# A change to a kernel

A Trainium2 kernel in Tile for eight cores. Each change is traced through the code before it is run; then its result is given, and at the end why.

## The inputs

From the reference program:

~~~python
D_MODEL = 1024
BATCH = 1
SEQ = 2048
DEPTH = 1
NORM_EPS = 1e-6
D_MIX = 2 * D_MODEL
GLA_HEADS = 4
GLA_DK = D_MODEL // (2 * GLA_HEADS)
GLA_DV = D_MODEL // GLA_HEADS
GLA_KEY = GLA_HEADS * GLA_DK
GLA_VAL = GLA_HEADS * GLA_DV
GLA_GATE_RANK = 16
GLA_TAU = 16.0
GLA_CHUNK = 64
SSD_INNER = D_MIX - GLA_VAL
SSD_HEAD_DIM = 64
SSD_HEADS = SSD_INNER // SSD_HEAD_DIM
SSD_GROUPS = 2
SSD_STATE = 128
SSD_CONV = 4
SSD_CHUNK = 128
SSD_CONV_DIM = SSD_INNER + 2 * SSD_GROUPS * SSD_STATE
PROJ_SIZES = (GLA_KEY, GLA_KEY, GLA_VAL, GLA_VAL, GLA_GATE_RANK,
              SSD_INNER, SSD_CONV_DIM, SSD_HEADS)
D_PROJ = sum(PROJ_SIZES)
PROJ_SPLITS = tuple(sum(PROJ_SIZES[:i + 1]) for i in range(len(PROJ_SIZES) - 1))
kernel_name = "hybrid_gla_ssd_parallel_heads"
_drawn_inputs = setup_float32
def setup_float32(seed: int = 0) -> dict:
    key = jax.random.key(0)
    ks = jax.random.split(key, 20)
    f32 = jnp.float32
    nrm = lambda k, shape, s: jax.random.normal(k, shape, f32) * s
    dt0 = jnp.exp(jax.random.uniform(ks[10], (DEPTH, SSD_HEADS), f32,
                                     np.log(1e-3).astype(np.float32), np.log(1e-1).astype(np.float32)))
    return {
        "x": nrm(ks[0], (BATCH, SEQ, D_MODEL), 1.0),
        "c": nrm(ks[1], (BATCH, D_MODEL), 1.0),
        "ada_w": nrm(ks[2], (DEPTH, D_MODEL, 3 * D_MODEL), D_MODEL ** -0.5),
        "ada_b": nrm(ks[3], (DEPTH, 3 * D_MODEL), 0.01),
        "pre_norm_w": 1.0 + nrm(ks[4], (DEPTH, D_MODEL), 0.1),
        "w_in": nrm(ks[5], (DEPTH, D_MODEL, D_PROJ), D_MODEL ** -0.5),
        "gla_gate_w2": nrm(ks[6], (DEPTH, GLA_GATE_RANK, GLA_KEY), GLA_GATE_RANK ** -0.5),
        "gla_gate_b": nrm(ks[7], (DEPTH, GLA_KEY), 0.1),
        "gla_norm_w": 1.0 + nrm(ks[8], (DEPTH, GLA_DV), 0.1),
        "conv_w": nrm(ks[9], (DEPTH, SSD_CONV, SSD_CONV_DIM), SSD_CONV ** -0.5),
        "conv_b": nrm(ks[11], (DEPTH, SSD_CONV_DIM), 0.01),
        "dt_bias": dt0 + jnp.log(-jnp.expm1(-dt0)),
        "a_log": jnp.log(jax.random.uniform(ks[12], (DEPTH, SSD_HEADS), f32, 1.0, 16.0)),
        "d_skip": 1.0 + nrm(ks[13], (DEPTH, SSD_HEADS), 0.1),
        "ssd_norm_w": 1.0 + nrm(ks[14], (DEPTH, SSD_INNER), 0.1),
        "w_out": nrm(ks[15], (DEPTH, D_MIX, D_MODEL), D_MIX ** -0.5),
        "post_norm_w": 1.0 + nrm(ks[16], (DEPTH, D_MODEL), 0.1),
    }
def setup_float32(seed=0):
    import zlib
    import numpy as np
    out = dict(_drawn_inputs(seed))
    spreads = {}
    factors = {'ada_b': 4.112, 'conv_b': 8.0, 'd_skip': 20.717}
    for name, (base, spread) in spreads.items():
        noise = np.random.default_rng([zlib.crc32(name.encode()), seed]).standard_normal(out[name].shape)
        drawn = base * np.exp(spread * noise) if base else spread * noise
        out[name] = __import__('jax').numpy.asarray(drawn.astype(out[name].dtype))
    for name, factor in factors.items():
        out[name] = (out[name] * factor).astype(out[name].dtype)
    return out
def setup_inputs():
    return {k: jnp.asarray(v).astype(jnp.bfloat16) for k, v in setup_float32(0).items()}
~~~

## The kernel

This version passes the check below. Lines that stand in the diff are not repeated here, as marked.

~~~python
# ... lines 1 to 3 stand in the diff
from concourse import mybir
BF = mybir.dt.bfloat16
F32 = mybir.dt.float32
ACT = mybir.ActivationFunctionType
OP = mybir.AluOpType
ALL = [list(range(8))]
R8 = ("core_a", "core_b", "hbm")
EPS = 1e-6
DM = 1024
C_Q, C_K, C_V, C_G, C_GL, C_Z, C_X, C_B, C_C, C_DT = 0, 512, 1024, 2048, 3072, 3088, 4112, 5136, 5392, 5648
def input_shard_spec():
    return {"ada_w": (None, None, R8), "ada_b": (None, R8)}
def kernel(tc, ins, outs):
    nc = tc.nc
    V, S, G, T, SY = nc.vector, nc.scalar, nc.gpsimd, nc.tensor, nc.sync
    out = outs[0][:, :, :]
    ins = {k: v[tuple(slice(None) for _ in v.shape)] for k, v in ins.items()}
    pid = nc.partition_id()
    tri = np.zeros((128, 4, 128), np.float32)
    tri[:, 0] = np.eye(128)
# ... lines 24 to 35 stand in the diff
        W2 = es.enter_context(tc.sbuf_pool(name="work", bufs=4))
        PA = es.enter_context(tc.psum_pool(name="pa", bufs=5))
        PB = es.enter_context(tc.psum_pool(name="pb", bufs=3))
        def sb(shape, dt, name, tag=None):
            return P.tile(shape, dt, name=name, tag=tag or name)
        def pa():
            return PA.tile([128, 512], F32, name="pa", tag="pa")
        def pb(dt=F32):
# ... lines 44 to 132 stand in the diff
        amine = sb([1, 384], F32, "amine")
        V.tensor_tensor(amine[:], pada[0:1, 0:384], adab[:], op=OP.add)
        aall = sb([8, 384], F32, "aall")
        with tc.collective(replica_groups=ALL, shared_outs=[aall[:]], sems=1) as cc:
# ... lines 137 to 176 stand in the diff
        for c in range(2):
            for k in range(8):
                o, i = hT[:, k, 4 + 128 * c:132 + 128 * c], pxt[c][:, 128 * k:128 * k + 128]
                if k % 2:
                    V.tensor_scalar(o, i, sc[:, 0, k:k + 1], sc[:, 1, k:k + 1], op0=OP.mult, op1=OP.add)
                else:
                    S.activation(o, i, ACT.Identity, scale=sc[:, 0, k:k + 1], bias=sc[:, 1, k:k + 1])
        th = sb([128, 8, 4], F32, "th")
        V.tensor_tensor(th[:], pxh[:], sc[:, 2, :].unsqueeze(2).to_broadcast([128, 8, 4]), op=OP.mult)
        V.tensor_tensor(hT[:, :, 0:4], th[:], sc[:, 3, :].unsqueeze(2).to_broadcast([128, 8, 4]), op=OP.add)
        def projT(o, w, j, m=128, lo=4):
            for k in range(8):
                T.matmul(o, w[:, k, j:j + m], hT[:, k, lo:260], start=(k == 0), stop=(k == 7))
        pg = pb()
        projT(pg[0:16, 0:256], w_gl, 0, 16)
        glT = sb([16, 256], BF, "glT")
        V.tensor_copy(glT[:], pg[0:16, 0:256])
        pd = pb()
        for c in range(2):
            for k in range(8):
                T.matmul(pd[:, 16 * c:16 * c + 16], hT[:, k, 4 + 128 * c:132 + 128 * c], w_dt[:, k, :], start=(k == 0), stop=(k == 7))
        zb = sb([128, 4, 256], F32, "zb", "ta")
        for hp in range(2):
            p = pa()
            for h2 in range(2):
                h = 2 * hp + h2
                T.matmul(p[:, 256 * h2:256 * h2 + 256], w2[:, 128 * h:128 * h + 128], glT[:], start=True, stop=True)
            for h2 in range(2):
                h = 2 * hp + h2
                V.tensor_scalar_add(zb[:, h, :], p[:, 256 * h2:256 * h2 + 256], pcol("gla_gate_b", h))
        zb2 = zb[:].rearrange("p h t -> p (h t)")
        az = sb([128, 1024], F32, "az", "tb")
        V.scalar_tensor_tensor(az[:], zb2, -1.0, zb2, op0=OP.mult, op1=OP.min)
        S.activation(az[:], az[:], ACT.Exp)
        S.activation(az[:], az[:], ACT.Ln, bias=1.0)
        V.scalar_tensor_tensor(az[:], zb2, 0.0, az[:], op0=OP.min, op1=OP.subtract)
        bc = sb([128, 8, 128], F32, "bc", "tc")
        V.tensor_tensor_scan(bc[:].rearrange("p a b -> p (a b)"), msk[:].rearrange("p a b -> p (a b)"), az[:], 0.0, op0=OP.mult, op1=OP.add)
        bm = sb([128, 8], F32, "bm")
        V.tensor_copy(bm[:], bc[:, :, 63])
        V.tensor_tensor(bc[:], bc[:], bm[:].unsqueeze(2).to_broadcast([128, 8, 128]), op=OP.subtract)
        eq = sb([128, 4, 256], F32, "eq")
        ek = sb([128, 4, 256], F32, "ek", "te")
        bc2 = bc[:].rearrange("p (h c) t -> p h (c t)", h=4)
        S.activation(eq[:], bc2, ACT.Exp, scale=1.0 / 16)
        S.activation(ek[:], bc2, ACT.Exp, scale=-1.0 / 16)
        fde = sb([128, 3, 8], F32, "fde")
        S.activation(fde[:, 0, :], bm[:], ACT.Exp, scale=1.0 / 16)
        S.activation(fde[:, 1, :], bc[:, :, 127], ACT.Exp, scale=1.0 / 16)
        V.tensor_tensor(fde[:, 2, :], fde[:, 0, :], fde[:, 1, :], op=OP.mult)
        fv = fde[:].rearrange("p x (h c) -> p x h c", c=2)
        mf = sb([128, 4, 4], F32, "mf")
        V.tensor_tensor(mf[:, 0, :], fv[:, 1, :, 0], fv[:, 0, :, 1], op=OP.mult)
        V.tensor_tensor(mf[:, 1, :], fv[:, 1, :, 0], fv[:, 2, :, 1], op=OP.mult)
        V.tensor_tensor(mf[:, 2, :], fv[:, 2, :, 0], fv[:, 0, :, 1], op=OP.mult)
        V.tensor_tensor(mf[:, 3, :], fv[:, 2, :, 0], fv[:, 2, :, 1], op=OP.mult)
        send = sb([128, 8, 264], BF, "send")
        V.memset(send[:], 0.0)
        dx = sb([128, 2, 16], F32, "dx")
        V.tensor_tensor(dx[:], pd[:, 0:32].rearrange("p (c h) -> p c h", c=2), dtb[:].unsqueeze(1).to_broadcast([128, 2, 16]), op=OP.add)
        da = sb([128, 2, 16], F32, "da")
        V.scalar_tensor_tensor(da[:], dx[:], -1.0, dx[:], op0=OP.mult, op1=OP.min)
        S.activation(da[:], da[:], ACT.Exp)
        S.activation(da[:], da[:], ACT.Ln, bias=1.0)
        dt = sb([128, 2, 16], F32, "dt")
        V.scalar_tensor_tensor(dt[:], dx[:], 0.0, da[:], op0=OP.max, op1=OP.add)
        A = sb([128, 16], F32, "A")
        S.activation(A[:], alog[:], ACT.Exp)
        af = sb([128, 2, 16], F32, "af")
        V.scalar_tensor_tensor(af[:], dt[:], -1.0, A[:].unsqueeze(1).to_broadcast([128, 2, 16]), op0=OP.mult, op1=OP.mult)
        ab = sb([128, 2, 16], BF, "ab")
        V.tensor_copy(ab[:], af[:])
        pe = pb()
        ab2 = ab[:].rearrange("p c h -> p (c h)")
        T.matmul(pe[:, 0:32], trils, ab2, start=True, stop=True)
        T.matmul(pe[:, 32:64], ones, ab2, start=True, stop=True)
        dec = sb([128, 2, 2, 16], F32, "dec")
        S.activation(dec[:].rearrange("p a c h -> p (a c h)"), pe[:, 0:64], ACT.Exp)
        wx = sb([128, 3, 16], F32, "wx")
        V.tensor_tensor(wx[:, 0:2, :], dt[:], dec[:, 0], op=OP.mult)
        V.tensor_tensor(wx[:, 2, :], wx[:, 0, :], dec[:, 1, 1], op=OP.mult)
        sd = sb([128, 8, 3], F32, "sd")
        V.tensor_copy(sd[:, :, 0:1].rearrange("p (h v) o -> p h (v o)", v=2), mf[:, 3, :].unsqueeze(2).to_broadcast([128, 4, 2]))
# ... lines 260 to 291 stand in the diff
            for c in range(2):
# ... lines 293 to 299 stand in the diff
                for h2 in range(2):
                    h = 2 * hp + h2
                    T.matmul(p[:, 256 * h2:256 * h2 + 256], kr[:, h, c, :], vr[:, c, 256 * h:256 * h + 256], start=True, stop=True)
                for h2 in range(2):
                    h = 2 * hp + h2
                    pp = p[:, 256 * h2:256 * h2 + 256]
                    if c == 0:
                        V.tensor_scalar_mul(kvf[:, h, :], pp, mf[:, 0, h:h + 1])
# ... lines 308 to 326 stand in the diff
            for g in range(2):
                T.transpose(p[:, (2 * c + g) * 128:(2 * c + g) * 128 + 128], xc[:, 8 + g, 128 * c:128 * c + 128], ident)
        S.copy(br[:].rearrange("p c g n -> p (c g n)"), p[:, 0:512])
        xrow = sb([128, 2, 1024], BF, "xrow")
        for c in range(2):
            p = pb(BF)
            for b in range(8):
                T.transpose(p[:, 128 * b:128 * b + 128], xc[:, b, 128 * c:128 * c + 128], ident)
            S.copy(xrow[:, c, :], p[:])
        xv = xrow[:].rearrange("p c (h d) -> p c h d", d=64)
        xe = sb([128, 3, 16, 64], BF, "xe", "tg")
        xd = sb([128, 2, 16, 64], BF, "xd")
        def bc64(a):
            return a.unsqueeze(2).to_broadcast([128, 16, 64])
# ... lines 341 to 347 stand in the diff
            T.matmul(p[:], br[:, 0, g, :], xe[:, 0, 8 * g:8 * g + 8, :].rearrange("p h d -> p (h d)"), start=True, stop=True)
            S.copy(st0[:, 8 * g:8 * g + 8, :].rearrange("p h d -> p (h d)"), p[:])
            p = pb()
# ... lines 351 to 357 stand in the diff
            cc.wait_inc(rs, inc, acquire=[recv[:]])
        rd = sb([128, 8, 3], F32, "rd")
# ... lines 360 to 376 stand in the diff
            cc.wait_inc(rs, inc, acquire=[sin[:]])
        qd = sb([128, 4, 256], BF, "qd")
        for hp in range(2):
            p = pa()
            for h2 in range(2):
                projT(p[:, 256 * h2:256 * h2 + 256], w_q, 128 * (2 * hp + h2))
            V.scalar_tensor_tensor(qd[:, 2 * hp:2 * hp + 2, :], p[:].rearrange("p (h t) -> p h t", h=2), 128.0 ** -0.5, eq[:, 2 * hp:2 * hp + 2, :], op0=OP.mult, op1=OP.mult)
        at = sb([128, 2, 4, 128], BF, "at")
        for c in range(2):
            p = pb()
# ... lines 387 to 394 stand in the diff
            for g in range(2):
                T.matmul(p[:, (2 * c + g) * 128:(2 * c + g) * 128 + 128], xc[:, 8 + g, 128 * c:128 * c + 128], xc[:, 10 + g, 128 * c:128 * c + 128], start=True, stop=True)
        V.tensor_tensor(cbm[:].rearrange("p c g t -> p (c g) t"), p[:].rearrange("p (x t) -> p x t", x=4), triu.unsqueeze(1).to_broadcast([128, 4, 128]), op=OP.mult)
        for c in range(2):
            for g in range(2):
                V.tensor_tensor(dm[:, c, 8 * g:8 * g + 8, :], dm[:, c, 8 * g:8 * g + 8, :], cbm[:, c, g, :].unsqueeze(1).to_broadcast([128, 8, 128]), op=OP.mult)
                V.tensor_tensor(eb[:, c, 8 * g:8 * g + 8, :], eb[:, c, 8 * g:8 * g + 8, :], xc[:, 10 + g, 128 * c:128 * c + 128].unsqueeze(1).to_broadcast([128, 8, 128]), op=OP.mult)
        gs = sb([128, 8, 256], BF, "gs", "ta")
        zs = sb([128, 8, 256], BF, "zs", "tb")
        for w, d in ((w_g, gs), (w_z, zs)):
            for b in range(4):
# ... lines 406 to 436 stand in the diff
                    h = 2 * hp + h2
                    sx = (s0, s1)[c]
                    for vb in range(2):
                        o = p[:, (2 * h2 + vb) * 128:(2 * h2 + vb) * 128 + 128]
                        T.matmul(o, vr[:, c, 256 * h + 128 * vb:256 * h + 128 * vb + 128], at[:, c, h, :], start=True, stop=False)
                        T.matmul(o, sx[:, h, vb, :], qd[:, h, cs], start=False, stop=True)
                sq = W2.tile([128, 512], BF, name="sq", tag="w1")
                S.activation(sq[:], p[:], ACT.Square)
                for h2 in range(2):
                    h = 2 * hp + h2
                    for vb in range(2):
                        T.matmul(ss_[:, 128 * h:128 * h + 128], ones, sq[:, (2 * h2 + vb) * 128:(2 * h2 + vb) * 128 + 128], start=(vb == 0), stop=(vb == 1))
                pv = p[:].rearrange("p (h v t) -> p h v t", h=2, v=2)
                gv = gs[:].rearrange("p (h v) t -> p h v t", v=2)
                for vb in range(2):
                    V.scalar_tensor_tensor(to[:, 2 * hp:2 * hp + 2, vb, :], pv[:, :, vb, :], pcol("gla_norm_w", vb), gv[:, 2 * hp:2 * hp + 2, vb, cs], op0=OP.mult, op1=OP.mult)
            rg = W2.tile([128, 4, 128], F32, name="rg", tag="rg", bufs=2)
            rsqrt(rg[:].rearrange("p h t -> p (h t)"), ss_[:], 1.0 / 256)
# ... lines 455 to 461 stand in the diff
                    for t2 in range(2):
                        h = 8 * g + 2 * b + t2
                        o = p[64 * t2:64 * t2 + 64, 128 * b:128 * b + 128]
                        sl = (sin[:, h // 2, 128 + 64 * t2:192 + 64 * t2], ssd1[:, h // 2, 64 * t2:64 * t2 + 64])[c]
                        T.matmul(o, xd[:, c, h, :], dm[:, c, h, :], start=True, stop=False)
                        T.matmul(o, sl, eb[:, c, h, :], start=False, stop=True)
                yt = W2.tile([128, 4, 128], BF, name="yt", tag="w1")
                for b in range(4):
                    V.scalar_tensor_tensor(yt[:, b, :], xc[:, 4 * g + b, cs], dcol[:, 4 * g + b:4 * g + b + 1], p[:, 128 * b:128 * b + 128], op0=OP.mult, op1=OP.add)
                V.tensor_tensor(y2[:, 4 * g:4 * g + 4, :], yt[:], zs[:, 4 * g:4 * g + 4, cs], op=OP.mult)
                sq = W2.tile([128, 512], BF, name="sq", tag="w1")
                S.activation(sq[:], y2[:, 4 * g:4 * g + 4, :].rearrange("p a t -> p (a t)"), ACT.Square)
                for b in range(4):
                    T.matmul(ss_[:, 128 * g:128 * g + 128], ones, sq[:, 128 * b:128 * b + 128], start=(b == 0), stop=(b == 3))
            rg = W2.tile([128, 2, 128], F32, name="rgs", tag="w1")
# ... lines 477 to 501 stand in the diff
                cc.wait_inc(rs, inc, acquire=[hd])
            ov = out[0].rearrange("(r c p) d -> c p r d", c=2, p=128)
            SY.dma_start(out=ov[c], in_=hd)
~~~

## The check

Each version is built for the chip and then run in the instruction-level simulator with its race detector on. The run must end, and the outputs must be finite and agree with the reference within bounds. A version can fail by a data race, a semaphore race, a deadlock, NaN or inf, wrong values, a read of memory that it has not written, or a refusal by the build. The simulator fills memory that was never written with NaN and refuses most reads of bytes that still belong to an earlier tile. Tile gives a tile its slot at its first write; tiles of one tag take their slots in the order in which the code first writes them, while other ready work may be reordered; a deadlock over slots is found when the kernel is built.

## Change 1, to the kernel above

~~~diff
--- before.py
+++ after.py
@@ -1,3 +1,4 @@
+import ml_dtypes
 import numpy as np
 import concourse.bass as bass
 import concourse.tile as tile
@@ -24,12 +25,15 @@
     tri[:, 1] = np.triu(np.ones((128, 128)))
     tri[:, 2] = np.tril(np.ones((128, 128)), -1)
     tri[:, 3] = 1.0
-    c_tri = nc.inline_tensor(tri.reshape(128, 512), name="c_tri")
+    c_tri = nc.inline_tensor(tri.reshape(128, 512).astype(ml_dtypes.bfloat16), name="c_tri")
+    sel = np.zeros((8, 4, 128), np.float32)
+    sel[:, 3, 0:8] = np.eye(8)
+    for i in range(3):
+        sel[5 + i, i, :] = 1.0
+    c_sel = nc.inline_tensor(sel.reshape(8, 512), name="c_sel")
     flg = np.ones((8, 128), np.float32)
     flg[0] = 0.0
     c_flag = nc.inline_tensor(flg, name="c_flag")
-    smask = np.ones((1024,), np.float32)
-    smask[::128] = 0.0
     from contextlib import ExitStack
     with ExitStack() as es:
         P = es.enter_context(tc.sbuf_pool(name="main", bufs=1))
@@ -44,89 +48,79 @@
             return PB.tile([128, 512 if dt == F32 else 1024], dt, name="pb", tag="pb")
         def dma(o, i):
             return SY.dma_start(out=o, in_=i)
-        prow = sb([96, 128], BF, "prow")
+        crow = sb([8, 128], BF, "crow")
+        dma(crow[:], ins["c"][0].rearrange("(b p) -> b p", p=128))
+        adaw = sb([128, 8, 384], BF, "adaw", "tg")
+        dma(adaw[:], ins["ada_w"][0].rearrange("(k p) n -> p k n", p=128))
+        cb = sb([128, 4, 128], BF, "cb")
+        S.dma_start(out=cb[:], in_=c_tri[:, :].rearrange("p (a b) -> p a b", a=4))
+        xr = sb([128, 2, DM], BF, "xr")
+        xh = W2.tile([4, DM], BF, name="xh", tag="w2", bufs=3)
+        S.dma_start(out=xr[:], in_=ins["x"][0, bass.ds(pid * 256, 256), :].rearrange("(c p) d -> p c d", p=128))
+        S.dma_start(out=xh[:], in_=ins["x"][0, bass.ds((pid * 256 + 2044) % 2048, 4), :])
+        adab = sb([1, 384], BF, "adab")
+        dma(adab[:], ins["ada_b"])
+        sels = sb([8, 4, 128], F32, "sels")
+        S.dma_start(out=sels[:], in_=c_sel[:, :].rearrange("p (a b) -> p a b", a=4))
+        flag = sb([128, 1], F32, "flag")
+        S.dma_start(out=flag[:], in_=c_flag[bass.ds(pid, 1), :].rearrange("a p -> p a"))
+        prow = sb([88, 128], BF, "prow")
         r = 0
         offs = {}
-        for nm, n in (("c", 8), ("pre_norm_w", 8), ("gla_gate_b", 4), ("gla_norm_w", 2), ("conv_w", 48), ("conv_b", 12), ("ssd_norm_w", 8)):
+        for nm, n in (("pre_norm_w", 8), ("conv_w", 48), ("conv_b", 12), ("gla_gate_b", 4), ("gla_norm_w", 2), ("ssd_norm_w", 8)):
             src = ins[nm][0]
             if nm == "conv_w":
                 src = src.rearrange("a (b p) -> (a b) p", p=128)
             else:
                 src = src.rearrange("(b p) -> b p", p=128)
-            SY.dma_start(out=prow[r:r + n, :], in_=src)
+            G.dma_start(out=prow[r:r + n, :], in_=src)
             offs[nm] = r
             r += n
         NR = r
-        adaw = sb([128, 8, 384], BF, "adaw", "tg")
-        dma(adaw[:], ins["ada_w"][0].rearrange("(k p) n -> p k n", p=128))
-        adab = sb([1, 384], BF, "adab")
-        dma(adab[:], ins["ada_b"])
-        xr = sb([128, 2, DM], BF, "xr")
-        xh = W2.tile([4, DM], BF, name="xh", tag="w2")
-        SY.dma_start(out=xr[:], in_=ins["x"][0, bass.ds(pid * 256, 256), :].rearrange("(c p) d -> p c d", p=128))
-        SY.dma_start(out=xh[:], in_=ins["x"][0, bass.ds((pid * 256 + 2044) % 2048, 4), :])
-        cons = W2.tile([128, 4, 128], F32, name="cons", tag="w2")
-        S.dma_start(out=cons[:], in_=c_tri[:, :].rearrange("p (a b) -> p a b", a=4))
-        flag = sb([128, 1], F32, "flag")
-        S.dma_start(out=flag[:], in_=c_flag[bass.ds(pid, 1), :].rearrange("a p -> p a"))
+        w2 = sb([16, 512], BF, "w2")
+        dma(w2[:], ins["gla_gate_w2"][0])
         dtb = sb([128, 16], BF, "dtb")
-        S.dma_start(out=dtb[:], in_=ins["dt_bias"].to_broadcast([128, 16]))
+        dma(dtb[:], ins["dt_bias"].to_broadcast([128, 16]))
         alog = sb([128, 16], BF, "alog")
-        S.dma_start(out=alog[:], in_=ins["a_log"].to_broadcast([128, 16]))
-        pnw = sb([128, DM], BF, "pnw")
-        S.dma_start(out=pnw[:], in_=ins["post_norm_w"].to_broadcast([128, DM]))
-        dcol = sb([128, 8], BF, "dcol")
-        dsk = ins["d_skip"].rearrange("a (b t) -> t (a b)", t=2)
-        for t2 in range(2):
-            S.dma_start(out=dcol[64 * t2:64 * t2 + 64, :], in_=dsk[t2:t2 + 1, :].to_broadcast([64, 8]))
-        w2 = sb([16, 512], BF, "w2")
-        S.dma_start(out=w2[:], in_=ins["gla_gate_w2"][0])
+        dma(alog[:], ins["a_log"].to_broadcast([128, 16]))
         win = ins["w_in"][0].rearrange("(k p) n -> p k n", p=128)
-        def wload(c0, n, name, tag=None):
-            t = sb([128, 8, n], BF, name, tag)
-            dma(t[:], win[:, :, c0:c0 + n])
-            return t
-        w_gl = wload(C_GL, 16, "w_gl")
-        w_dt = wload(C_DT, 16, "w_dt")
-        w_k = wload(C_K, 512, "w_k")
-        w_v = [wload(C_V + 512 * i, 512, f"w_v{i}") for i in range(2)]
-        w_b = wload(C_B, 256, "w_b")
-        w_x = [wload(C_X + 512 * i, 512, f"w_x{i}") for i in range(2)]
-        w_q = wload(C_Q, 512, "w_q")
-        w_c = wload(C_C, 256, "w_c")
-        w_g = [wload(C_G + 512 * i, 512, f"w_g{i}") for i in range(2)]
-        w_z = [wload(C_Z + 512 * i, 512, f"w_z{i}", ("w_k", "w_v0")[i]) for i in range(2)]
-        w_o = []
-        for i in range(4):
-            t = sb([128, 4, DM], BF, f"w_o{i}", ("w_v1", "w_x0", "w_x1", "w_q")[i])
-            dma(t[:], ins["w_out"][0].rearrange("(k p) n -> p k n", p=128)[:, 4 * i:4 * i + 4, :])
-            w_o.append(t)
-        cb = sb([128, 4, 128], BF, "cb")
-        V.tensor_copy(cb[:], cons[:])
-        id8 = sb([8, 8], F32, "id8")
-        V.tensor_copy(id8[:], cons[0:8, 0, 0:8])
+        wout = ins["w_out"][0].rearrange("(k p) n -> p k n", p=128)
+        def wload(t, c0, n, o=0):
+            dma(t[:, :, o:o + n], win[:, :, c0:c0 + n])
+        w_gl = sb([128, 8, 16], BF, "w_gl")
+        w_dt = sb([128, 8, 16], BF, "w_dt")
+        w_v = sb([128, 8, 1024], BF, "w_v")
+        w_x = sb([128, 8, 1024], BF, "w_x")
+        w_b = sb([128, 8, 256], BF, "w_b")
+        w_c = sb([128, 8, 256], BF, "w_c")
+        w_k = sb([128, 8, 512], BF, "w_k")
+        w_q = sb([128, 8, 512], BF, "w_q")
+        w_g = sb([128, 8, 1024], BF, "w_g")
+        wload(w_gl, C_GL, 16)
+        wload(w_dt, C_DT, 16)
+        wload(w_v, C_V, 512)
+        wload(w_b, C_B, 256)
         ident, triu, trils, ones = (cb[:, i, :] for i in range(4))
+        id8 = sels[:, 3, 0:8]
         epsd = sb([128, 1], F32, "epsd")
         V.memset(epsd[:], EPS)
-        msk = W2.tile([128, 8, 128], BF, name="msk", tag="w2")
+        msk = W2.tile([128, 8, 128], BF, name="msk", tag="w2", bufs=3)
         V.memset(msk[:], 1.0)
         V.memset(msk[:, :, 0:1], 0.0)
         S.preload_act_table_set("natural_log_exp_and_others")
         def rsqrt(o, i, scale):
             S.activation(o, i, ACT.Ln, bias=epsd[0:i.shape[0], :], scale=scale)
             S.activation(o, o, ACT.Exp, scale=-0.5)
-        pt = pb(BF)
-        T.transpose(pt[:, 0:NR], prow[0:NR, :], ident[0:NR, 0:NR])
-        par = sb([128, NR], F32, "par")
-        V.tensor_copy(par[:], pt[:, 0:NR])
-        def pcol(nm, i):
-            return par[:, offs[nm] + i:offs[nm] + i + 1]
+        pc = pb(BF)
+        T.transpose(pc[:, 0:8], crow[:], ident[0:8, 0:8])
+        ccol = sb([128, 8], F32, "ccol")
+        V.tensor_copy(ccol[:], pc[:, 0:8])
         ce = sb([128, 8], F32, "ce")
-        S.activation(ce[:], par[:, 0:8], ACT.Exp, scale=-1.0)
+        S.activation(ce[:], ccol[:], ACT.Exp, scale=-1.0)
         V.tensor_scalar_add(ce[:], ce[:], 1.0)
         V.reciprocal(ce[:], ce[:])
         cact = sb([128, 8], BF, "cact")
-        V.tensor_tensor(cact[:], ce[:], par[:, 0:8], op=OP.mult)
+        V.tensor_tensor(cact[:], ce[:], ccol[:], op=OP.mult)
         pada = pb()
         for k in range(8):
             T.matmul(pada[0:1, 0:384], cact[:, k:k + 1], adaw[:, k, :], start=(k == 0), stop=(k == 7))
@@ -137,40 +131,75 @@
             (rs,) = cc.sems
             inc = cc.remote_dma_broadcast_einops(aall[:], amine[:], remote_sem=rs, repeat="R p f -> S (R p) f")
             cc.wait_inc(rs, inc, acquire=[aall[:]])
-        agd = nc.dram_tensor("agd", [8, 384], F32)
-        S.dma_start(out=agd[:, :], in_=aall[:])
+        V.tensor_copy(w_v[0:1, 0, 512:513], aall[0:1, 0:1])
+        wload(w_v, C_V + 512, 512, 512)
+        wload(w_x, C_X, 512)
+        wload(w_x, C_X + 512, 512, 512)
+        wload(w_k, C_K, 512)
+        wload(w_q, C_Q, 512)
+        wload(w_c, C_C, 256)
+        wload(w_g, C_G, 512)
+        wload(w_g, C_G + 512, 512, 512)
+        dcol = sb([128, 8], BF, "dcol")
+        dsk = ins["d_skip"].rearrange("a (b t) -> t (a b)", t=2)
+        for t2 in range(2):
+            dma(dcol[64 * t2:64 * t2 + 64, :], dsk[t2:t2 + 1, :].to_broadcast([64, 8]))
+        pnw = sb([128, DM], BF, "pnw")
+        dma(pnw[:], ins["post_norm_w"].to_broadcast([128, DM]))
+        w_z = sb([128, 8, 1024], BF, "w_z", "w_v")
+        wload(w_z, C_Z, 512)
+        wload(w_z, C_Z + 512, 512, 512)
+        w_o = []
+        for i, (tag, n) in enumerate((("w_x", 8), ("w_k", 4), ("w_q", 4))):
+            t = sb([128, n, DM], BF, f"w_o{i}", tag)
+            for j in range(0, n, 4):
+                b = len(w_o)
+                dma(t[:, j:j + 4, :], wout[:, b:b + 4, :])
+                w_o += [(t, j + q) for q in range(4)]
+        def wo(b):
+            t, j = w_o[b]
+            return t[:, j, :]
         ss = sb([128, 3], F32, "ss")
         V.memset(ss[:], 1.0)
-        junk = W2.tile([128, DM], BF, name="junk", tag="w2")
-        for c in range(2):
-            junk = W2.tile([128, DM], BF, name="junk", tag="w2")
+        junk = W2.tile([128, DM], BF, name="junk", tag="w2", bufs=3)
+        for c in range(2):
+            junk = W2.tile([128, DM], BF, name="junk", tag="w2", bufs=3)
             S.activation(junk[:], xr[:, c, :], ACT.Square, accum_out=ss[:, c:c + 1])
-        junk = W2.tile([128, DM], BF, name="junk", tag="w2")
+        junk = W2.tile([128, DM], BF, name="junk", tag="w2", bufs=3)
         S.activation(junk[0:4, :], xh[:], ACT.Square, accum_out=ss[0:4, 2:3])
         rst = sb([128, 3], F32, "rst")
         rsqrt(rst[:], ss[:], 1.0 / DM)
         xn = sb([128, 2, DM], BF, "xn", "td")
-        xhn = W2.tile([4, DM], BF, name="xhn", tag="w2")
+        xhn = W2.tile([4, DM], BF, name="xhn", tag="w2", bufs=3)
         for c in range(2):
             V.tensor_scalar_mul(xn[:, c, :], xr[:, c, :], rst[:, c:c + 1])
         V.tensor_scalar_mul(xhn[:], xh[:], rst[0:4, 2:3])
         pxt = []
         for c in range(2):
-            p = pa().bitcast(BF) if False else PA.tile([128, 1024], BF, name="pa", tag="pa")
+            p = PA.tile([128, 1024], BF, name="pa", tag="pa")
             for k in range(8):
                 T.transpose(p[:, 128 * k:128 * k + 128], xn[:, c, 128 * k:128 * k + 128], ident)
             pxt.append(p)
         pxh = PA.tile([128, 8, 4], BF, name="pa", tag="pa")
         for k in range(8):
             T.transpose(pxh[:, k, :], xhn[:, 128 * k:128 * k + 128], ident[0:4, 0:4])
+        pt = pb(BF)
+        T.transpose(pt[:, 0:NR], prow[0:NR, :], ident[0:NR, 0:NR])
+        par = sb([128, NR], F32, "par")
+        V.tensor_copy(par[:], pt[:, 0:NR])
+        def pcol(nm, i):
+            return par[:, offs[nm] + i:offs[nm] + i + 1]
+        diag = sb([128, 48, 128], BF, "diag", "dg")
+        for i in range(48):
+            V.tensor_scalar_mul(diag[:, i, :], ident, pcol("conv_w", i))
         pst = pb()
         for j in range(3):
-            T.transpose(pst[:, 8 * j:8 * j + 8], aall[:, 128 * j:128 * j + 128], id8[:])
+            T.transpose(pst[:, 8 * j:8 * j + 8], aall[:, 128 * j:128 * j + 128], id8)
         sc = sb([128, 4, 8], F32, "sc")
         ad = sb([128, 8, 3], F32, "ad")
         V.tensor_copy(ad[:].rearrange("p r j -> p j r"), pst[:, 0:24].rearrange("p (j r) -> p j r", j=3))
         adv = ad[:].rearrange("p r j -> p (r j)")
-        V.scalar_tensor_tensor(sc[:, 0, :], adv[:, 8:16], 1.0, par[:, 8:16], op0=OP.add, op1=OP.mult)
+        V.scalar_tensor_tensor(sc[:, 0, :], adv[:, 8:16], 1.0, par[:, 0:8], op0=OP.add, op1=OP.mult)
         V.tensor_copy(sc[:, 1, :], adv[:, 0:8])
         V.tensor_scalar_mul(sc[:, 2:4, :], sc[:, 0:2, :], flag[:])
         hT = sb([128, 8, 260], BF, "hT")
@@ -260,32 +289,51 @@
         V.tensor_tensor(sd[:, :, 1:3], dec[:, 1, 0].rearrange("p (s t) -> p s t", t=2), dec[:, 1, 1].rearrange("p (s t) -> p s t", t=2), op=OP.mult)
         V.tensor_copy(send[:, :, 256:259], sd[:])
         V.tensor_tensor(send[:, :, 259:262], sd[:], send[:, :, 256:259], op=OP.subtract)
-        ua = sb([128, 2, 16, 128], BF, "ua", "th")
-        for c in range(2):
-            for h in range(16):
-                G.tensor_scalar_mul(ua[:, c, h, :], triu, af[:, c, h:h + 1])
+        vr = sb([128, 2, 1024], BF, "vr")
+        for c in range(2):
+            for i in range(2):
+                p = pa()
+                for k in range(8):
+                    T.matmul(p[:], hT[:, k, 4 + 128 * c:132 + 128 * c], w_v[:, k, 512 * i:512 * i + 512], start=(k == 0), stop=(k == 7))
+                S.copy(vr[:, c, 512 * i:512 * i + 512], p[:])
         dm = sb([128, 2, 16, 128], BF, "dm")
         eb = sb([128, 2, 16, 128], BF, "eb")
         for c in range(2):
             for h4 in range(4):
-                u = ua[:, c, 4 * h4:4 * h4 + 4, :].rearrange("p h t -> p (h t)")
+                ua = W2.tile([128, 4, 128], BF, name="ua", tag="ua", bufs=2)
+                for h in range(4):
+                    V.tensor_scalar_mul(ua[:, h, :], triu, af[:, c, 4 * h4 + h:4 * h4 + h + 1])
+                u = ua[:].rearrange("p h t -> p (h t)")
                 for lhs, dst in ((trils, dm), (ones, eb)):
-                    p = pa()
+                    p = pb()
                     T.matmul(p[:], lhs, u, start=True, stop=True)
                     S.activation(dst[:, c, 4 * h4:4 * h4 + 4, :].rearrange("p h t -> p (h t)"), p[:], ACT.Exp)
+        xc = sb([128, 12, 256], BF, "xc")
+        def conv(w, j0, blk0, n):
+            for b2 in range(0, n, 2):
+                po = pb()
+                for i2 in range(2):
+                    b = b2 + i2
+                    blk = blk0 + b
+                    p = pa()
+                    projT(p[:, 0:260], w, j0 + 128 * b, lo=0)
+                    pr = W2.tile([128, 260], BF, name="pr", tag="pr")
+                    if i2:
+                        V.tensor_copy(pr[:], p[:, 0:260])
+                    else:
+                        S.copy(pr[:], p[:, 0:260])
+                    o = po[:, 256 * i2:256 * i2 + 256]
+                    for i in range(4):
+                        T.matmul(o, diag[:, 12 * i + blk, :], pr[:, 1 + i:257 + i], start=(i == 0), stop=(i == 3))
+                    S.activation(xc[:, blk, :], o, ACT.Silu, bias=pcol("conv_b", blk))
+        conv(w_b, 0, 8, 2)
+        conv(w_x, 0, 0, 8)
         kd = sb([128, 4, 256], BF, "kd")
         for hp in range(2):
             p = pa()
             for h2 in range(2):
                 projT(p[:, 256 * h2:256 * h2 + 256], w_k, 128 * (2 * hp + h2))
             V.tensor_tensor(kd[:, 2 * hp:2 * hp + 2, :], p[:].rearrange("p (h t) -> p h t", h=2), ek[:, 2 * hp:2 * hp + 2, :], op=OP.mult)
-        vr = sb([128, 2, 1024], BF, "vr")
-        for c in range(2):
-            for i in range(2):
-                p = pa()
-                for k in range(8):
-                    T.matmul(p[:], hT[:, k, 4 + 128 * c:132 + 128 * c], w_v[i][:, k, :], start=(k == 0), stop=(k == 7))
-                S.copy(vr[:, c, 512 * i:512 * i + 512], p[:])
         kr = sb([128, 4, 2, 128], BF, "kr")
         p = pb(BF)
         for h in range(4):
@@ -293,7 +341,7 @@
                 T.transpose(p[:, (2 * h + c) * 128:(2 * h + c) * 128 + 128], kd[:, h, 128 * c:128 * c + 128], ident)
         V.tensor_copy(kr[:].rearrange("p h c k -> p (h c k)"), p[:])
         kvf = sb([128, 4, 256], F32, "kvf", "td")
-        tmp = sb([128, 4, 256], F32, "tmp", "tf")
+        tmp = sb([128, 4, 256], F32, "tmp", "ta")
         for c in range(2):
             for hp in range(2):
                 p = pb()
@@ -308,19 +356,6 @@
                         V.tensor_scalar_mul(tmp[:, h, :], pp, mf[:, 1, h:h + 1])
                     else:
                         V.scalar_tensor_tensor(send[:, 2 * h:2 * h + 2, 0:128], pp.rearrange("p (v x) -> p v x", v=2), fv[:, 1, h, 1:2], tmp[:, h, :].rearrange("p (v x) -> p v x", v=2), op0=OP.mult, op1=OP.add)
-        xc = sb([128, 12, 256], BF, "xc")
-        def conv(w, j, blk):
-            p = pa()
-            projT(p[:, 0:260], w, j, lo=0)
-            acc = W2.tile([128, 256], F32, name="acc", tag="w1")
-            V.tensor_scalar(acc[:], p[:, 1:257], pcol("conv_w", blk), pcol("conv_b", blk), op0=OP.mult, op1=OP.add)
-            for i in range(1, 4):
-                V.scalar_tensor_tensor(acc[:], p[:, 1 + i:257 + i], pcol("conv_w", 12 * i + blk), acc[:], op0=OP.mult, op1=OP.add)
-            S.activation(xc[:, blk, :], acc[:], ACT.Silu)
-        for g in range(2):
-            conv(w_b, 128 * g, 8 + g)
-        for b in range(8):
-            conv(w_x[b // 4], 128 * (b % 4), b)
         br = sb([128, 2, 2, 128], BF, "br")
         p = pb(BF)
         for c in range(2):
@@ -341,7 +376,7 @@
         for i, c in ((0, 0), (2, 0), (1, 1)):
             V.tensor_tensor(xe[:, i], xv[:, c], bc64(wx[:, i, :]), op=OP.mult)
         for c in range(2):
-            G.tensor_tensor(xd[:, c], xv[:, c], bc64(dt[:, c, :]), op=OP.mult)
+            V.tensor_tensor(xd[:, c], xv[:, c], bc64(dt[:, c, :]), op=OP.mult)
         st0 = sb([128, 16, 64], F32, "st0")
         for g in range(2):
             p = pb()
@@ -351,7 +386,7 @@
             T.matmul(p[:], br[:, 0, g, :], xe[:, 2, 8 * g:8 * g + 8, :].rearrange("p h d -> p (h d)"), start=True, stop=False)
             T.matmul(p[:], br[:, 1, g, :], xe[:, 1, 8 * g:8 * g + 8, :].rearrange("p h d -> p (h d)"), start=False, stop=True)
             S.copy(send[:, 4 * g:4 * g + 4, 128:256], p[:].rearrange("p (s x) -> p s x", s=4))
-        recv = sb([128, 8, 264], BF, "recv")
+        recv = sb([128, 8, 264], BF, "recv", "tc")
         with tc.collective(replica_groups=ALL, shared_outs=[recv[:]], sems=1) as cc:
             (rs,) = cc.sems
             inc = cc.remote_dma_broadcast_einops(recv[:], send[:], remote_sem=rs, rearrange="R p S f -> S p R f")
@@ -360,17 +395,15 @@
         V.tensor_tensor(rd[:], recv[:, :, 256:259], recv[:, :, 259:262], op=OP.add)
         back = sb([128, 8, 256], BF, "back", "te")
         V.memset(back[:, 0, :], 0.0)
-        prev = W2.tile([128, 256], F32, name="sp", tag="w1")
-        V.memset(prev[:], 0.0)
-        for i in range(7):
+        V.tensor_copy(back[:, 1, :], recv[:, 0, 0:256])
+        prev = recv[:, 0, 0:256]
+        for i in range(1, 7):
             cur = W2.tile([128, 256], F32, name="sp", tag="w1")
-            V.scalar_tensor_tensor(cur[:, 0:128], prev[:, 0:128], rd[:, i, 0:1], recv[:, i, 0:128], op0=OP.mult, op1=OP.add)
-            for t2 in range(2):
-                lo = 128 + 64 * t2
-                V.scalar_tensor_tensor(cur[:, lo:lo + 64], prev[:, lo:lo + 64], rd[:, i, 1 + t2:2 + t2], recv[:, i, lo:lo + 64], op0=OP.mult, op1=OP.add)
+            for j, lo, hi in ((0, 0, 128), (1, 128, 192), (2, 192, 256)):
+                V.scalar_tensor_tensor(cur[:, lo:hi], prev[:, lo:hi], rd[:, i, j:j + 1], recv[:, i, lo:hi], op0=OP.mult, op1=OP.add)
             S.copy(back[:, i + 1, :], cur[:])
             prev = cur
-        sin = sb([128, 8, 256], BF, "sin", "tc")
+        sin = sb([128, 8, 256], BF, "sin", "send")
         with tc.collective(replica_groups=ALL, shared_outs=[sin[:]], sems=1) as cc:
             (rs,) = cc.sems
             inc = cc.remote_dma_broadcast_einops(sin[:], back[:], remote_sem=rs, rearrange="R p S f -> S p R f")
@@ -387,8 +420,7 @@
             for h in range(4):
                 T.matmul(p[:, 128 * h:128 * h + 128], kd[:, h, 128 * c:128 * c + 128], qd[:, h, 128 * c:128 * c + 128], start=True, stop=True)
             V.tensor_tensor(at[:, c], p[:].rearrange("p (h t) -> p h t", h=4), triu.unsqueeze(1).to_broadcast([128, 4, 128]), op=OP.mult)
-        for g in range(2):
-            conv(w_c, 128 * g, 10 + g)
+        conv(w_c, 0, 10, 2)
         cbm = sb([128, 2, 2, 128], BF, "cbm")
         p = pb()
         for c in range(2):
@@ -406,31 +438,36 @@
                 p = pa()
                 for b2 in range(2):
                     j = 2 * b + b2
-                    projT(p[:, 256 * b2:256 * b2 + 256], w[j // 4], 128 * (j % 4))
+                    projT(p[:, 256 * b2:256 * b2 + 256], w, 128 * j)
                 S.activation(d[:, 2 * b:2 * b + 2, :].rearrange("p a t -> p (a t)"), p[:], ACT.Silu)
         for i in range(8):
-            V.tensor_scalar_mul(w_o[2 + i // 4][:, i % 4, :], w_o[2 + i // 4][:, i % 4, :], pcol("ssd_norm_w", i))
+            V.tensor_scalar_mul(wo(8 + i), wo(8 + i), pcol("ssd_norm_w", i))
         gbc = sb([128, DM], F32, "gbc", "tg")
-        SY.dma_start(out=gbc[:], in_=agd[:, :].rearrange("(o r) f -> o (r f)", o=1)[:, 2048:3072].to_broadcast([128, DM]))
-        G.tensor_tensor(gbc[:], gbc[:], pnw[:], op=OP.mult)
+        for c0, pieces in ((0, ((0, 128, 384), (1, 0, 256))), (512, ((1, 256, 384), (2, 0, 384)))):
+            p = pb()
+            o = 0
+            for i, lo, hi in pieces:
+                T.matmul(p[:, o:o + hi - lo], sels[:, i, :], aall[:, lo:hi], start=True, stop=True)
+                o += hi - lo
+            V.tensor_tensor(gbc[:, c0:c0 + 512], p[:], pnw[:, c0:c0 + 512], op=OP.mult)
         s0 = sb([128, 4, 2, 128], BF, "s0", "kr")
         s1 = sb([128, 4, 2, 128], BF, "s1", "eq")
         for h in range(4):
             si = sin[:, 2 * h:2 * h + 2, 0:128]
             V.tensor_scalar_mul(s0[:, h], si, fv[:, 0, h, 0:1])
             V.scalar_tensor_tensor(s1[:, h], si, mf[:, 2, h:h + 1], kvf[:, h, :].rearrange("p (v x) -> p v x", v=2), op0=OP.mult, op1=OP.add)
-        t1 = sb([128, 16, 64], F32, "t1", "tf")
+        t1 = sb([128, 16, 64], F32, "t1", "te")
         sv = sin[:, :, 128:256].rearrange("p s (t d) -> p s t d", d=64)
         for t2 in range(2):
             V.tensor_tensor(t1[:].rearrange("p (s t) d -> p s t d", t=2)[:, :, t2, :], sv[:, :, t2, :], dec[:, 1, 0].rearrange("p (s t) -> p s t", t=2)[:, :, t2].unsqueeze(2).to_broadcast([128, 8, 64]), op=OP.mult)
         ssd1 = sb([128, 8, 128], BF, "ssd1", "xrow")
         V.tensor_tensor(ssd1[:].rearrange("p s x -> p (s x)"), t1[:].rearrange("p h d -> p (h d)"), st0[:].rearrange("p h d -> p (h d)"), op=OP.add)
-        mixT = sb([128, 16, 256], BF, "mixT", "th")
-        hout = nc.dram_tensor("hout", [2, 128, 8, DM], BF)
+        mixT = sb([128, 16, 256], BF, "mixT", "dg")
+        og = [sb([128, 8, DM], BF, f"og{i}", ("w_g", "w_v")[i]) for i in range(2)]
         for c in range(2):
             cs = slice(128 * c, 128 * c + 128)
             ss_ = pb()
-            to = W2.tile([128, 4, 2, 128], BF, name="to", tag="w2")
+            to = W2.tile([128, 4, 2, 128], BF, name="to", tag="w2", bufs=3)
             for hp in range(2):
                 p = pa()
                 for h2 in range(2):
@@ -455,7 +492,7 @@
             for h in range(4):
                 V.tensor_tensor(mixT[:, 2 * h:2 * h + 2, cs], to[:, h], rg[:, h, :].unsqueeze(1).to_broadcast([128, 2, 128]), op=OP.mult)
             ss_ = pb()
-            y2 = W2.tile([128, 8, 128], BF, name="y2", tag="w2")
+            y2 = W2.tile([128, 8, 128], BF, name="y2", tag="w2", bufs=3)
             for g in range(2):
                 p = pa()
                 for b in range(4):
@@ -477,25 +514,27 @@
             rsqrt(rg[:].rearrange("p h t -> p (h t)"), ss_[:, 0:256], 1.0 / 512)
             for g in range(2):
                 V.tensor_tensor(mixT[:, 8 + 4 * g:12 + 4 * g, cs], y2[:, 4 * g:4 * g + 4, :], rg[:, g, :].unsqueeze(1).to_broadcast([128, 4, 128]), op=OP.mult)
+        for c in range(2):
+            cs = slice(128 * c, 128 * c + 128)
             fs = W2.tile([128, 2], F32, name="fs", tag="fs")
             pos = []
             for i in range(2):
                 p = pa()
                 for b in range(16):
-                    T.matmul(p[:], mixT[:, b, cs], w_o[b // 4][:, b % 4, 512 * i:512 * i + 512], start=(b == 0), stop=(b == 15))
+                    T.matmul(p[:], mixT[:, b, cs], wo(b)[:, 512 * i:512 * i + 512], start=(b == 0), stop=(b == 15))
                 sq = W2.tile([128, 512], BF, name="sq", tag="w1")
                 S.activation(sq[:], p[:], ACT.Square, accum_out=fs[:, i:i + 1])
                 pos.append(p)
             fr = W2.tile([128, 1], F32, name="fr", tag="fr")
             V.tensor_tensor(fr[:], fs[:, 0:1], fs[:, 1:2], op=OP.add)
             rsqrt(fr[:], fr[:], 1.0 / DM)
-            ob = W2.tile([128, DM], BF, name="ob", tag="w2")
+            ob = W2.tile([128, DM], BF, name="ob", tag="w2", bufs=3)
             for i in range(2):
                 sl = slice(512 * i, 512 * i + 512)
                 res = W2.tile([128, 512], F32, name="res", tag="rg", bufs=2)
                 V.scalar_tensor_tensor(res[:], pos[i][:], fr[:], gbc[:, sl], op0=OP.mult, op1=OP.mult)
                 V.tensor_tensor(ob[:, sl], res[:], xr[:, c, sl], op=OP.add)
-            hd = hout[c]
+            hd = og[c][:]
             with tc.collective(replica_groups=ALL, shared_outs=[hd], sems=1) as cc:
                 (rs,) = cc.sems
                 inc = cc.remote_dma_broadcast_einops(hd, ob[:], remote_sem=rs, repeat="R p f -> S p R f")
~~~

### Trace

1. Hunks in order.
 - Constants: `c_tri` becomes bf16; new `c_sel` [8,512] fp32; `smask` goes.
 - Loads: `crow`, `cb` and `sels` by DMA, `prow` [88,128] on GpSimd in a new row order, whole-width weight tiles, tag `w2` at `bufs=3`.
 - First collective: `agd` goes, and a one-element copy into `w_v` is added. `w_z` and `w_o` reuse tags `w_v`, `w_x`, `w_k`, `w_q`; new `diag`.
 - Middle: `vr` moves up, `ua` goes to VectorE, conv goes to TensorE through `pr` and `po`, `tmp` to tag `ta`, `recv` to `tc`, `sin` to `send`.
 - Scan over cores: starts from `recv[:, 0]`.
 - End: `gbc` by matmul, `t1` to `te`, `mixT` to `dg`, `hout` becomes `og` in SBUF, and the last loop is split in two.

2. Are the constants right? `cb` is [128,4,128] bf16 loaded from the bf16 `c_tri`; every entry is 0 or 1, so the cast is exact. `id8 = sels[:, 3, 0:8]` reads `sel[:, 3, 0:8] = np.eye(8)`, an fp32 operand on partitions 0-7 as `aall` is. The printed lines show no reader of `smask`.

3. Do the parameter offsets agree? `pre_norm_w` 0-7, `conv_w` 8-55, `conv_b` 56-67, `gla_gate_b` 68-71, `gla_norm_w` 72-73, `ssd_norm_w` 74-81; `NR` is 82, below 88. The transpose reads `prow[0:NR]`, all written. `sc` now reads `par[:, 0:8]`, the new place of `pre_norm_w`. The old `par[:, 0:8]` held `c`; its readers now use `ccol`, written from the transpose of `crow`.

4. Can three `w2` slots deadlock? First writes run `xh`, `msk`, `junk` c=0, `junk` c=1, `junk` for `xh`, `xhn`. `xh` lives until `xhn` is made and `msk` until the scan, which leaves one slot. `junk` 0 is finished after its activation, so `junk` 1 takes that slot, then the third, then `xhn`. The outer `junk` before the loop is never written and takes none. Slots come from a free pool, so no rotation forces `xh` out early. At the end `to`, `y2`, `to`, `y2`, `ob`, `ob` never need more than two or three live at once.

5. Does the SBUF total fit? In bytes per partition, rounded to 32: loads through `w_dt` 16224; the seven large weights 73728, sum 89952; `epsd` to `rst` 5344, sum 95296; `td` 4096, `par` 352, `dg` 12288, `sc` and `ad` 224, `hT` 4160, `th` 128, `glT` 512, sum 117056.
 `ta`, `tb`, `tc` (4224) make 129472; `bm`, `eq`, `te`, `fde`, `mf`, `send` bring 142080; small dt and decay tiles 1184, sum 143264; `vr`, `dm`, `eb` 20480; `xc` 6144; `kd`, `kr`, `br` 5120; `xrow`, `xd`, `st0` 12288; `rd` 96; `qd`, `at`, `cbm` 5120: 192512.
 The work pool is 6144 + 4096 (`w1`) + 2176 (`pr`) + 2048 (`ua`) + 4096 (`rg`) + 256 = 18816. The sum is 211328. The Trainium skill's SBUF page gives about 208 KiB usable, so about 1.5 KiB remains. It is tight, but it fits.

6. What does `V.tensor_copy(w_v[0:1, 0, 512:513], aall[0:1, 0:1])` do to the data? The following `wload(w_v, C_V + 512, 512, 512)` covers columns 512 to 1023, so that element is overwritten before `vr` reads it. The tracked write-after-write makes the load wait for the collective; nothing the collective needs comes after that load.

7. Can the weight reuse block the SP queue? `w_z` waits for `vr`, which needs `w_v` and `hT`. `w_o0` waits for conv on `w_x`, `w_o1` for `kd`, `w_o2` for `qd`. All source weights, `w_c` and `w_g` included, are loaded ahead of these; `qd` needs no later DMA. No cycle is found. The list: tile 0 gives blocks 0-7 in two loads (`b` = 0, 4), tile 1 blocks 8-11, tile 2 blocks 12-15, each reached by `wo(b)` at the right row.

8. Is the conv equal to the old one? `diag[:, 12 * i + blk, :]` holds tap i of block blk, and `pr[:, 1 + i:257 + i]` ends at 260 for i=3, the width of `pr`. `conv(w_b, 0, 8, 2)` writes 8-9, `conv(w_x, 0, 0, 8)` 0-7, `conv(w_c, 0, 10, 2)` 10-11, each before its reader. `conv_b` enters as the Silu bias, per partition, before the function. The only new rounding is `pr` to bf16.

9. Do the two groups in `po` spoil each other? Group 0 fills columns 0-255 and stops, then group 1 starts in 256-511. The PSUM page says `first_mm` clears bits and leaves data, so closed group 0 survives. If the `pr` of i2=1 (VectorE) were ready before that of i2=0 (ScalarE), could the groups interleave? The Silu read of `o` stands between them in code and shares the bank; the bank tracker orders group 0, that read and group 1. The same ordering keeps ScalarE off the bank while TensorE writes it.

10. PSUM slots: `pd` holds one `pb` bank until `dx`; `pe` and the others use the remaining two. `po` and `pa` come from different pools, and both are drained inside the loop. The end loop holds two `pa` per chunk of five.

11. Is `gbc` the old flat slice 2048:3072? 2048 = 5·384 + 128: row 5 columns 128-383 (256), row 6 0-255 (256), then row 6 256-383 (128) and row 7 (384). `sel[5 + i, i, :] = 1.0` picks rows 5, 6, 7. Each half is 512 columns, one bank. The multiply has one PSUM input, `p`; `pnw` is SBUF.

12. Core scan: `back[:, 1]` = `recv[:, 0]`, as the old i=0 with a zero `prev`. For i=1, `prev` is the bf16 slice; `cur` goes to `back[:, 2]`; i=6 writes `back[:, 7]`. All eight rows are written.

13. Tag chains: `tc` bc→recv, where bc's last reads are `eq`, `ek` and `fde`; `te` ek→back→t1; `ta` zb→tmp→gs; `dg` diag→mixT, after `conv(w_c)`; `w_g`→`og0`; `w_v`→`w_z`→`og1`. Writes follow this code order and every reader precedes the next tile's writer, except that the loads of `w_z` stand in code before `vr` reads `w_v` (step 7).

14. Peers write `sin` where `send` lay, and `t1` takes `back`. Could a broadcast still be reading its source? The release of a tile depends on all its accessors, the broadcast among them, and peers wait for a collective's ready signals before writing `sin`. How the local send's completion is counted is not in the printed lines; this is the main doubt. `og` rests on the same signals, with [128,8,1024] matching `R p f -> S p R f`, and `SY.dma_start` follows `cc.wait_inc`.

15. Weighing: no certain fault has turned up. Riskiest is the remote write of `sin` into the slot of `send`, closed by the release of `send` after its broadcast together with `cc.wait_inc(rs, inc, acquire=[sin[:]])`; next is the tight SBUF total. The forecast is a pass, with a race on a reused broadcast source the likeliest miss.

Verdict before the run: it passes the check (chance of passing: 80 in 100).

### Result

The version passed the check.

## Why change 1 passed

A near version deadlocked:

~~~text
concourse.bass_interp.DeadlockException: Deadlock detected!
Tile th_336 (needed by I-337, InstTensorTensor from kernel.py::214) is waiting for a slot of tag 'th' (without tag= or offset=, a tile's tag is its name) of pool 'main' (bufs=1); all of that tag's slots are held by diag_260.
Tile back_858 (needed by I-859, InstMemset from kernel.py::397) is waiting for a slot of tag 'te' of pool 'main' (bufs=1); all of that tag's slots are held by ek_389.
Tile w_o0_205 (needed by I-206, InstDMACopy from kernel.py::50) is waiting for a slot of tag 'w_x' of pool 'main' (bufs=1); all of that tag's slots are held by w_x_145.
[cut]
~~~

From that version to this one:

~~~diff
--- before.py
+++ after.py
@@ -190,5 +190,5 @@
         def pcol(nm, i):
             return par[:, offs[nm] + i:offs[nm] + i + 1]
-        diag = sb([128, 48, 128], BF, "diag", "th")
+        diag = sb([128, 48, 128], BF, "diag", "dg")
         for i in range(48):
             V.tensor_scalar_mul(diag[:, i, :], ident, pcol("conv_w", i))
@@ -463,5 +463,5 @@
         ssd1 = sb([128, 8, 128], BF, "ssd1", "xrow")
         V.tensor_tensor(ssd1[:].rearrange("p s x -> p (s x)"), t1[:].rearrange("p h d -> p (h d)"), st0[:].rearrange("p h d -> p (h d)"), op=OP.add)
-        mixT = sb([128, 16, 256], BF, "mixT", "th")
+        mixT = sb([128, 16, 256], BF, "mixT", "dg")
         og = [sb([128, 8, DM], BF, f"og{i}", ("w_g", "w_v")[i]) for i in range(2)]
         for c in range(2):
~~~

The break could most easily come from a tile tag that equals another tile's name. `th = sb([128, 8, 4], F32, "th")` gives no tag, and `tag=tag or name` puts it in tag `th`, with one slot in pool `main` (`bufs=1`).

In the near version `diag` carried tag `"th"` and is first written before `th`. The message says `th_336` waits and the slot is "held by diag_260". `diag` is released only after its last conv matmul, in `conv(w_c, 0, 10, 2)`. Every conv reads `pr`, made by `projT(..., lo=0)` from all 260 columns of `hT`, and `V.tensor_tensor(hT[:, :, 0:4], th[:], ...)` needs `th`. So `th` waits for `diag`, `diag` for conv, conv for `th`. The other two lines are likely downstream: `w_x` is read by conv, and `ek` by `kd`, which reads only columns 4 to 259 of `hT` but whose `pa` tiles are first written after those of conv.

Here `diag` and `mixT` use `"dg"`, which no other printed tile uses. `mixT` follows the last conv, so that chain has no loop. In the earlier kernel `ua` and `mixT` shared `th` safely because both come after `th` in code.

The rule, one slot per tag given in order of first writes, comes from the stated check and the message; that a slot is freed only after all its tile's accessors comes from the Tile page.

The trace in hindsight. The forecast was right, but the trace never tested the place where the near version broke. Step 13 walks "`dg` diag→mixT" and step 5 lists `th` as its own 128 bytes, without asking whether a tag collides with the untagged `th`. Step 7 says "No cycle is found" for weight reuse; that holds, yet it takes `hT` as available. Step 10 leaves `pe` two banks, although `pe` depends on `dx`, which has by then read `pd`; that errs on the safe side. Step 15 is wrong in one part: `cc.wait_inc(rs, inc, acquire=[sin[:]])` does not help to close the remote write over `send`. It declares a coming count and makes this core's later accesses of `sin` wait for it; it does not hold back a peer's write of `sin` over `send`. The SBUF sum recounts to 211328, leaving about 1,500 bytes of about 212,800. The pass settles the space total, and for the simulator the doubt of step 14 about `sin` over `send`; on a chip that is not run. Step 14 rested on a completion count that it says is not printed.

To carry over. When a long-lived tile gets a reused tag in a one-slot pool, search for tiles whose default tag is that name, and check whether the tile's last reader depends on a later tile waiting for the same slot.
